# A change to a kernel

A Trainium2 kernel in Tile. Each change is traced through the code before it is run; then its result is given, and at the end why.

## The inputs

From the reference program:

~~~python
D_MODEL = 1024
BATCH = 1
SEQ = 2048
DEPTH = 1
GRID_W = 64
CTX_LEN = 256
RMS_EPS = 1e-6
N_BRANCH = 3
F_WIDTH = D_MODEL // 4
F_GROUPS = 4
F_GROUP_DIM = F_WIDTH // F_GROUPS
S5_WIDTH = D_MODEL // 4
S5_GROUP_DIM = 16
S5_GROUPS = S5_WIDTH // S5_GROUP_DIM
S5_STATE = 64
S5_DT_MIN = 1e-3
S5_DT_MAX = 1e-1
NA_WIDTH = D_MODEL // 2
NA_HEAD_DIM = 64
NA_HEADS = NA_WIDTH // NA_HEAD_DIM
NA_KH = 8
NA_KW = 16
D_FF = 4 * D_MODEL
OFF_S5 = F_WIDTH
OFF_Q = OFF_S5 + S5_WIDTH
OFF_K = OFF_Q + NA_WIDTH
OFF_V = OFF_K + NA_WIDTH
OFF_G = OFF_V + NA_WIDTH
IN_WIDTH = OFF_G + N_BRANCH * D_MODEL
kernel_name = "hybrid_fnet_s5_natten_diffusion_block"
~~~

The reference program's inputs, by name, type and shape:

~~~text
x: float32 [1, 2048, 1024]
c: float32 [1, 1024]
ctx: float32 [1, 256, 1024]
c_ctx: float32 [1024]
w_mod: float32 [1, 1024, 6144]
b_mod: float32 [1, 6144]
g_norm1: float32 [1, 1024]
g_norm2: float32 [1, 1024]
w_in: float32 [1, 1024, 5120]
w_br_a: float32 [1, 256, 1024]
w_br_b: float32 [1, 256, 1024]
w_br_c: float32 [1, 512, 1024]
w_out: float32 [1, 1024, 1024]
s5_lam_re: float32 [1, 2, 16, 64]
s5_lam_im: float32 [1, 2, 16, 64]
s5_log_dt: float32 [1, 2, 16]
s5_b_re: float32 [1, 2, 16, 64, 16]
s5_b_im: float32 [1, 2, 16, 64, 16]
s5_c_re: float32 [1, 2, 16, 16, 64]
s5_c_im: float32 [1, 2, 16, 16, 64]
s5_d: float32 [1, 16, 16]
s5_w_glu: float32 [1, 256, 256]
na_rpb: float32 [1, 8, 15, 31]
w_ff1: float32 [1, 1024, 4096]
w_ff2: float32 [1, 4096, 1024]
g_final: float32 [1024]
~~~

## The kernel

This version passes the check below. Parts that the changes do not touch are left out, as marked.

~~~python
import math
from contextlib import ExitStack
import numpy as np
import concourse.bass as bass
import concourse.tile as tile
from concourse import mybir
from concourse._compat import with_exitstack
from concourse.masks import make_identity
F32 = mybir.dt.float32
F32R = mybir.dt.float32r
I32 = mybir.dt.int32
AF = mybir.ActivationFunctionType
OP = mybir.AluOpType
AX = mybir.AxisListType
PSUM = bass.MemoryType.PSUM
DRAM = bass.MemoryType.DRAM
P = 128
D = 1024
KT = D // P
S = 2048
CTX = 256
HALF = 1024
NB = 512
FF = 4096
# ... lines 25 to 32 left out
def constants():
# ... lines 34 to 54 left out
    for g in range(2):
        s = slice(g * 64, g * 64 + 64)
# ... lines 57 to 79 left out
def f32(t):
    return t.bitcast(F32)
@with_exitstack
def block_kernel(ctx: ExitStack, tc: tile.TileContext, I, out, C, stages=None, taps=None):
# ... lines 84 to 86 left out
    pool = lambda name, bufs=1, **kw: tc.tile_pool(name=name, bufs=bufs, **kw)
    dram = ctx.enter_context(pool("dram", space=DRAM))
    ps = ctx.enter_context(pool("ps", space=PSUM))
    const = ctx.enter_context(pool("const"))
    def psum(tag, shape=(P, NB), dt=F32):
        return ps.tile(list(shape), dt, name="ps_" + tag, tag=tag, bufs=PSB[tag])
    ud = dram.tile([256, 8, 320], F32, name="ud")
    zd = dram.tile([P, 16, 256], F32, name="zd")
    qd = dram.tile([8, P, S], F32, name="qd")
    kd = dram.tile([512, S + CTX], F32, name="kd")
    vd = dram.tile([8, P, 18, 64], F32, name="vd")
    hxd = dram.tile([KT, 2, P, HALF], F32, name="hxd")
    gd = dram.tile([3 * D, S], F32, name="gd")
    fad = dram.tile([256, S], F32, name="fad")
    sbd = dram.tile([256, 8, 256], F32, name="sbd")
    ncd = dram.tile([512, S], F32, name="ncd")
    rsd = dram.tile([8, S], F32, name="rsd")
    rid = dram.tile([8, S], F32, name="rid")
    kkd = dram.tile([2, 16, 16, 8, 16], F32, name="kkd")
    s5g = dram.tile([256, 8, 256], F32, name="s5g")
    rpd = dram.tile([120, 64, P], F32, name="rpd")
    gtd = dram.tile([2, D], F32, name="gtd")
    lmd = dram.tile([P, 512], F32, name="lmd")
    ld = dram.tile([8, P, 2, 256], F32, name="ld")
# ... lines 111 to 116 stand in the diff
    make_identity(nc, ident)
    ones = const.tile([P, P], F32, name="ones")
    nc.gpsimd.memset(ones, 1.0)
    half_neg = const.tile([P, 16], F32, name="half_neg")
    nc.gpsimd.memset(half_neg, -0.5)
    with tc.high_priority():
        vrow = const.tile([80, P], F32, name="vrow")
        nc.sync.dma_start(vrow[0:8], I["c"].rearrange("o (k p) -> (o k) p", p=P))
        nc.sync.dma_start(vrow[8:16], I["c_ctx"].rearrange("(k p) -> k p", p=P))
        nc.scalar.dma_start(vrow[16:24], I["g_norm1"].rearrange("o (k p) -> (o k) p", p=P))
        nc.scalar.dma_start(vrow[24:32], I["g_norm2"].rearrange("o (k p) -> (o k) p", p=P))
        nc.scalar.dma_start(vrow[32:80], I["b_mod"].rearrange("o (k p) -> (o k) p", p=P))
        pt = psum("t")
        nc.tensor.transpose(pt[:, 0:80], vrow, ident[0:80, 0:80])
        vcol = const.tile([P, 80], F32, name="vcol")
        nc.vector.tensor_copy(vcol, pt[:, 0:80])
        th = const.tile([P, 16], F32, name="th")
        nc.scalar.activation(th, vcol[:, 0:16], AF.Tanh, scale=0.5)
        nc.vector.scalar_tensor_tensor(th, th, 1.0, vcol[:, 0:16], op0=OP.add, op1=OP.mult)
        scol = const.tile([P, KT, 2], F32, name="scol")
        nc.vector.tensor_scalar(scol.rearrange("p k s -> p s k"), th.rearrange("p (s k) -> p s k", s=2),
                                0.5, None, op0=OP.mult)
    g1c = vcol[:, 16:24]
    g2c = vcol[:, 24:32]
    def splitw(raw, hi, lo, hi_eng="act", lo_eng="dve"):
        if hi_eng == "act":
            nc.scalar.activation(hi, raw, AF.Copy)
        else:
# ... lines 145 to 154 stand in the diff
        nc.scalar.activation(junk, xt, AF.Square, accum_out=st[:, 0:1])
        nc.vector.tensor_scalar(st[:, 1:2], st[:, 0:1], 1.0 / n, 1e-6, op0=OP.mult, op1=OP.add)
        nc.gpsimd.tensor_tensor(st[:, 2:3], st[:, 1:2], half_neg[:, 0:1], op=OP.pow)
        return st[:, 2:3]
    def norm_group(sb, tiles, which, hx, c0):
        n = len(tiles) * P
        for k in range(KT):
            pt = psum("t")
            for i, t in enumerate(tiles):
                nc.tensor.transpose(pt[:, i * P:(i + 1) * P], t[:, k * P:(k + 1) * P], ident)
            tmp = sb.tile([P, NB], F32, name="tmpT", bufs=3)
            sc, sh = (t[k][:, which:which + 1] for t in (acol, bcol))
            if k % 2:
                nc.scalar.activation(tmp[:, :n], pt[:, :n], AF.Identity, scale=sc, bias=sh)
            else:
                nc.vector.tensor_scalar(tmp[:, :n], pt[:, :n], sc, sh, op0=OP.mult, op1=OP.add)
            hi, lo = (t[:, c0:c0 + n] for t in hx[k])
            nc.scalar.activation(hi, tmp[:, :n], AF.Copy)
            nc.vector.tensor_tensor(lo, tmp[:, :n], f32(hi), op=OP.subtract)
    wst = ctx.enter_context(ExitStack())
    wp = wst.enter_context(pool("wp"))
    ev = wst.enter_context(pool("ev"))
    loads = []
    def wunit(cols, lo_eng="dve"):
        raw = wp.tile([P, KT, P], F32, name="wraw", bufs=2)
        loads.append(nc.sync.dma_start(raw, cols.rearrange("(k p) c -> p k c", p=P)).ins)
        hi = wp.tile([P, KT, P], F32R, name="whi", bufs=2)
        lo = wp.tile([P, KT, P], F32R, name="wlo", bufs=2)
        splitw(raw, hi, lo, lo_eng=lo_eng)
        return hi, lo
    acol = [const.tile([P, 2], F32, name=f"acol{c}") for c in range(KT)]
    bcol = [const.tile([P, 2], F32, name=f"bcol{c}") for c in range(KT)]
    a2 = const.tile([P, KT], F32, name="a2")
    b2 = const.tile([P, KT], F32, name="b2")
    dcol = const.tile([P, 16], F32, name="dcol")
    on_dve = (2,5)
    def modulation(m1, c):
        wm = m1.tile([P, KT, 2, P], F32, name="wm", bufs=6)
        for s in range(2):
            lm = nc.sync.dma_start(wm[:, :, s], I["w_mod"][0, :, s * D + c * P:s * D + (c + 1) * P].rearrange(
                "(k p) n -> p k n", p=P))
        pt = psum("t")
        if c in on_dve:
            acc = m1.tile([P, 2, 256], F32, name="macc", bufs=2)
            for w in range(2):
                for k in range(KT):
# ... lines 201 to 205 left out
        else:
            po = psum("g")
            for k in range(KT):
                nc.tensor.matmul(po[0:2, 0:256], scol[:, k], wm[:, k].rearrange("p s n -> p (s n)"),
                                 start=k == 0, stop=k == KT - 1)
            row = m1.tile([2, 256], F32, name="mrow", bufs=2)
            nc.scalar.activation(row, po[0:2, 0:256], AF.Copy)
        for s, dst in ((0, bcol[c]), (1, acol[c])):
# ... lines 214 to 217 left out
            else:
                nc.tensor.transpose(pt[:, s * 2:s * 2 + 2], row[:, s * P:(s + 1) * P], ident[0:2, 0:2])
# ... lines 220 to 222 left out
    def hx_tiles(pl, w, nm):
        return [tuple(pl.tile([P, w], F32R, name=f"{nm}{e}{k}") for e in "hl") for k in range(KT)]
# ... lines 225 to 227 left out
    def reload():
        hx = hx_tiles(hxp, HALF, "hx")
        for k in range(KT):
# ... lines 231 to 233 left out
    def products(wh, wl, blocks, kouter):
        def one(pt, blk, k):
            c0, w, hx, tok = blk
            h, l = hx[k]
            mm3(pt[:, :w], wh[:, k], wl[:, k], h[:, c0:c0 + w], l[:, c0:c0 + w], k == 0, k == KT - 1)
        if kouter:
            pts = [psum("g") for _ in blocks]
            for k in range(KT):
                for pt, blk in zip(pts, blocks):
                    one(pt, blk, k)
            for pt, blk in zip(pts, blocks):
                yield pt, blk[1], blk[3]
        else:
            for blk in blocks:
                pt = psum("g")
                for k in range(KT):
                    one(pt, blk, k)
                yield pt, blk[1], blk[3]
    def of_half(hx, half):
        return [(b * NB, NB, hx, half * HALF + b * NB) for b in range(2)]
    def a_unit(kind, n, blocks, lo_eng="dve", kouter=False):
        off = {"f": 0, "u": 256, "q": 512, "k": 1024, "v": 1536}[kind] + n * P
        wh, wl = wunit(w_in[:, off:off + P], lo_eng)
        for pt, w, tok in products(wh, wl, blocks, kouter):
            o = pt[:, :w]
            if kind == "u":
                nch = w // 8
                t = ev.tile([P, 8, 64], F32, name="ev", bufs=3)
                nc.scalar.activation(t[:, :, :nch], o.rearrange("p (c t) -> p t c", t=8), AF.Copy)
# ... lines 263 to 265 left out
            elif kind == "k":
                t = ev.tile([P, NB], F32, name="ev", bufs=3)
                nc.scalar.activation(t[:, :w], o, AF.Copy)
                nc.scalar.dma_start(kd[n * P:(n + 1) * P, tok:tok + w], t[:, :w])
            elif kind == "q":
                qh = ev.tile([P, NB], F32R, name="ev", bufs=3)
                ql = ev.tile([P, NB], F32R, name="ev", bufs=3)
                nc.scalar.activation(qh, o, AF.Copy, scale=0.125)
                nc.vector.scalar_tensor_tensor(ql, o, 0.125, f32(qh), op0=OP.mult, op1=OP.subtract)
                for hh2 in range(2):
                    s = slice(hh2 * 64, hh2 * 64 + 64)
                    nc.scalar.dma_start(qd[2 * n + hh2, 0:64, tok:tok + w], f32(qh)[s])
                    nc.scalar.dma_start(qd[2 * n + hh2, 64:128, tok:tok + w], f32(ql)[s])
            else:
                t = ev.tile([P, NB], F32, name="ev", bufs=3)
                nc.scalar.activation(t[:, :w], o, AF.Copy)
                p2 = psum("o")
                for i in range(w // P):
                    nc.tensor.transpose(p2[:, i * P:(i + 1) * P], t[:, i * P:(i + 1) * P], ident)
                t2 = ev.tile([P, NB], F32, name="ev", bufs=3)
                nc.scalar.activation(t2[:, :w], p2[:, :w], AF.Copy)
                if kind == "f":
                    for i in range(w // P):
                        a = tok // P + i
                        nc.scalar.dma_start(
                            zd[a * 8:(a + 1) * 8, :, n * P:(n + 1) * P].rearrange("i j c -> j i c"),
                            t2[:, i * P:(i + 1) * P])
                else:
                    for hh2 in range(2):
                        nc.scalar.dma_start(
                            vd[2 * n + hh2, :, tok // P:(tok + w) // P, :],
                            t2[:, :w].rearrange("p (a h c) -> p h a c", h=2, c=64)[:, hh2])
    def gate(n, hx, half, kouter=False):
        wh, wl = wunit(w_in[:, 2048 + n * P:2048 + (n + 1) * P])
        for pt, w, tok in products(wh, wl, of_half(hx, half), kouter):
            t = ev.tile([P, NB], F32, name="ev", bufs=3)
            nc.scalar.activation(t, pt, AF.Tanh, scale=0.5)
            nc.scalar.dma_start(gd[n * P:(n + 1) * P, tok:tok + NB], t)
    with pool("pa", side="right") as pa:
        hx0 = hx_tiles(pa, HALF, "hxa")
        hc = hx_tiles(pa, CTX, "hc")
        def load(px, src, row0, nt, bufs=4):
            tiles = []
            for i in range(nt):
                xt = px.tile([P, D], F32, name="xt", bufs=bufs)
                nc.sync.dma_start(xt, src[0, row0 + i * P:row0 + (i + 1) * P, :])
                r = rms_tile(px, xt, D)
                nc.vector.tensor_scalar(xt, xt, r, None, op0=OP.mult)
                tiles.append(xt)
            return tiles
        with tc.high_priority(), pool("m1") as m1, pool("px", side="right") as px:
            for c in range(KT):
                lm = modulation(m1, c)
                if c == 4:
                    with tc.issue_after(lm):
                        t0 = load(px, I["x"], 0, 4, 8)
            with tc.issue_after(lm):
                t1 = load(px, I["x"], 512, 4, 8)
            norm_group(px, t0, 0, hx0, 0)
            norm_group(px, t1, 0, hx0, 512)
            norm_group(px, load(px, I["ctx"], 0, 2, 8), 1, hc, 0)
# ... lines 327 to 336 left out
        for _ in prep5:
# ... lines 338 to 340 left out
        hx1 = hx_tiles(hxp, HALF, "hx")
        with pool("px", side="right") as px:
            for c0 in (0, 512):
                norm_group(px, load(px, I["x"], HALF + c0, 4), 0, hx1, c0)
        m2s = ExitStack()
        m2 = m2s.enter_context(pool("m2"))
        for part in range(8):
            base = 2048 + part * NB
            acc = m2.tile([P, NB], F32, name="acc", bufs=1)
            for k in range(KT):
                wm = m2.tile([P, NB], F32, name="wm2", bufs=3)
                nc.sync.dma_start(wm, I["w_mod"][0, k * P:(k + 1) * P, base:base + NB])
# ... lines 353 to 356 left out
            if part in (0, 1, 6, 7):
                row = m2.tile([1, NB], F32, name="row", bufs=1)
                nc.sync.dma_start(row, I["b_mod"][:, base:base + NB])
                pt = psum("t")
# ... lines 361 to 363 left out
            else:
                pt = psum("t")
                for k in range(4):
                    nc.tensor.matmul(pt[:, k:k + 1], acc[:, k * P:(k + 1) * P], ones[:, 0:1], start=True, stop=True)
                h = slice(part % 2 * 4, part % 2 * 4 + 4)
                bm = vcol[:, 32 + base // P:36 + base // P]
                if part < 4:
                    nc.vector.tensor_tensor(b2[:, h], pt[:, 0:4], bm, op=OP.add)
# ... lines 372 to 376 left out
        pt = psum("t")
# ... lines 378 to 384 left out
        pt = psum("t")
# ... lines 386 to 409 left out
    with pool("gl", side="right") as gl:
        wr = gl.tile([P, 2, 256], F32, name="wgr")
        nc.sync.dma_start(wr, I["s5_w_glu"][0].rearrange("(k p) n -> p k n", p=P))
        wh = gl.tile([P, 2, 256], F32R, name="wgh")
        wl = gl.tile([P, 2, 256], F32R, name="wgl")
        splitw(wr, wh, wl)
        for b in range(4):
            t = slice(2 * b, 2 * b + 2)
            G = gl.tile([P, 2, 2, 256], F32, name="G", bufs=2)
# ... lines 419 to 446 left out
    for _ in m:
        pass
    if taps is not None:
        taps(dict(scratch, a2=a2, b2=b2, gtd=gtd))
def fourier(g, ft):
    nc, psum, mm3, C = g.nc, g.psum, g.mm3, g.C
    zd, fad, ident = g.zd, g.fad, g.ident
# ... lines 454 to 460 left out
    for ch in range(2):
        A = ft.tile([P, 2, 10, P], F32, name="ftA")
        for jj in range(8):
# ... lines 464 to 468 left out
            wh = ft.tile([P, 2, 256], F32R, name="fwh", bufs=2)
            wl = ft.tile([P, 2, 256], F32R, name="fwl", bufs=2)
# ... lines 471 to 482 left out
        def turn(n):
# ... lines 484 to 588 left out
    v.tensor_tensor(cs, c0, a, op=OP.mult)
    v.tensor_tensor(b, s0, m1, op=OP.mult)
    v.tensor_tensor(cs, cs, b, op=OP.subtract)
    v.tensor_tensor(cs, cs, sg, op=OP.mult)
def cmul(v, tmp, ore, oim, ar, ai, br, bi):
    v.tensor_tensor(ore, ar, br, op=OP.mult)
    v.tensor_tensor(tmp, ai, bi, op=OP.mult)
    v.tensor_tensor(ore, ore, tmp, op=OP.subtract)
    v.tensor_tensor(oim, ar, bi, op=OP.mult)
    v.tensor_tensor(tmp, ai, br, op=OP.mult)
    v.tensor_tensor(oim, oim, tmp, op=OP.add)
def cmul_neg(v, tmp, ore, oim, ar, ai, br, nbi):
    v.tensor_tensor(ore, ar, br, op=OP.mult)
    v.tensor_tensor(tmp, ai, nbi, op=OP.mult)
    v.tensor_tensor(ore, ore, tmp, op=OP.add)
    v.tensor_tensor(oim, ar, nbi, op=OP.mult)
    v.tensor_tensor(tmp, ai, br, op=OP.mult)
    v.tensor_tensor(oim, oim, tmp, op=OP.subtract)
def s5_prep(g):
    nc, tc, pool, psum, I = g.nc, g.tc, g.pool, g.psum, g.I
    ident, kkd, lmd, ld, cd, dcol = g.ident, g.kkd, g.lmd, g.ld, g.cd, g.dcol
    v = nc.vector
    with pool("s5") as sp:
# ... lines 612 to 615 left out
        with pool("s5p") as pp:
# ... lines 617 to 631 left out
            xr = pp.tile([P, 16], F32, name="xr")
# ... lines 633 to 638 left out
            cs = pp.tile([P, 16], F32, name="cs")
# ... lines 640 to 643 left out
            t0 = pp.tile([P, 16], F32, name="t0")
            t1 = pp.tile([P, 16], F32, name="t1")
# ... lines 646 to 702 left out
        with pool("s5x") as sx:
# ... lines 704 to 713 left out
            for d in range(2):
                X = sx.tile([P, 2, 8, 8, 16], F32, name="X", bufs=2)
# ... lines 716 to 738 left out
            for d in range(2):
                X = Xs[d]
# ... lines 741 to 752 left out
                for a in range(0, 8, 2):
# ... lines 754 to 758 left out
                    L = sx.tile([P, 2, 2, 2, 64], F32, name="L", bufs=2)
# ... lines 760 to 765 left out
def s5(g):
    nc, tc, pool, psum, mm3, I = g.nc, g.tc, g.pool, g.psum, g.mm3, g.I
    ud, sbd, s5g, lmd, ld, kmd, cd = g.ud, g.sbd, g.s5g, g.lmd, g.ld, g.kmd, g.cd
    ident, kkd, dcol = g.ident, g.kkd, g.dcol
    v = nc.vector
    NC5 = 288
    with pool("s5", side="right") as sp:
# ... lines 773 to 786 left out
        with pool("s5x", side="right") as sx, pool("s5k", side="right") as sk:
            U = load_u(sx, 0, 8)
            for a in range(8):
                Uh, Ul = split_u(sx, U, a)
                L = sx.tile([P, 2, 2, P], F32, name="L", bufs=2)
# ... lines 792 to 820 left out
        with pool("ft", side="right") as ft:
            fourier(g, ft)
            with pool("s5c", side="right") as sc:
                for d in range(2):
# ... lines 825 to 830 left out
                    st = -1 if d == 0 else 1
# ... lines 832 to 867 left out
        with pool("s5r", side="right") as sr:
            for aa in range(4):
                gt = sr.tile([P, 2, 2, 256], F32, name="gt", bufs=2)
                U = load_u(sr, 2 * aa, 2)
                for a2 in range(2):
                    a = aa * 2 + a2
                    Uh, Ul = split_u(sr, U, a2)
# ... lines 875 to 878 left out
                    g.splitw(CT, Ch, Cl)
# ... lines 880 to 883 left out
                    g.splitw(KM, kmh, kml)
                    HT = sr.tile([P, 2, 2, 256], F32, name="HT", bufs=2)
                    for h in range(2):
                        hs = slice(h * 64, h * 64 + 64)
                        for d in range(2):
                            w = slice(31, 287) if d == 0 else slice(1, 257)
                            for c in range(2):
                                src = Sx[hs, c, d * 8 + a, w]
                                if c == 0:
                                    v.tensor_copy(HT[0:64, d, h], src)
                                else:
                                    nc.scalar.activation(HT[64:128, d, h], src, AF.Copy)
                    Hh = sr.tile([P, 2, 2, 256], F32R, name="Hh", bufs=2)
                    Hl = sr.tile([P, 2, 2, 256], F32R, name="Hl", bufs=2)
                    g.splitw(HT, Hh, Hl)
                    pt = psum("s")
                    for h in range(2):
                        o = pt[:, h * 256:(h + 1) * 256]
                        mm3(o, kmh[:, h], kml[:, h], Uh[:, h, 32:288], Ul[:, h, 32:288], True, False)
                        for d in range(2):
                            mm3(o, Ch[:, d, h], Cl[:, d, h], Hh[:, d, h], Hl[:, d, h], False, d == 1)
                    w = sr.tile([P, NB], F32, name="gw", bufs=2)
                    nc.scalar.activation(w, pt, AF.Square)
                    v.tensor_scalar(w, w, 0.044715, 1.0, op0=OP.mult, op1=OP.add)
                    v.tensor_tensor(w, pt, w, op=OP.mult)
                    nc.scalar.activation(w, w, AF.Tanh, scale=math.sqrt(2.0 / math.pi))
                    v.scalar_tensor_tensor(gt[:, a2].rearrange("p h c -> p (h c)"), w, 1.0, pt,
                                           op0=OP.add, op1=OP.mult)
                for t in range(8):
                    nc.scalar.dma_start(
                        s5g[aa * 64:(aa + 1) * 64, t, :].rearrange("(a n) c -> n a c", n=16),
                        gt[t * 16:(t + 1) * 16].rearrange("p a h c -> p (a h) c"))
def attention(g):
    nc, tc, pool, psum, mm3, I, C = g.nc, g.tc, g.pool, g.psum, g.mm3, g.I, g.C
    ident, qd, kd, vd, ncd, rsd, rid, rpd = g.ident, g.qd, g.kd, g.vd, g.ncd, g.rsd, g.rid, g.rpd
    v = nc.vector
    w_in = g.w_in
    LAG, NST = 12, 18
    with pool("at", side="right") as at:
# ... lines 923 to 926 left out
        def table(h):
            bt = at.tile([P, 23, 64], F32, name="bt", bufs=2)
            for j in range(2):
                t1 = at.tile([P, 7, 64], F32, name="t1", tag="kraw", bufs=2)
                for e in range(2):
                    nc.sync.dma_start(t1[e * 64:(e + 1) * 64],
                                      bap(rpd, (h * 15 + 1 - e + 7 * j) * 64 * P + 63, [[P - 1, 64], [64 * P, 7], [1, 64]]))
                v.tensor_tensor(bt[:, 7 * j:7 * j + 7], t1, cmask[:, None, :].to_broadcast([P, 7, 64]), op=OP.add)
# ... lines 935 to 938 left out
        def chunk(h, c):
            n = 512 if c < 4 else CTX
            raw = at.tile([P, NB], F32, name="kraw", bufs=2)
            for e in range(2):
                nc.sync.dma_start(raw[e * 64:(e + 1) * 64, :n], kd[h * 64:(h + 1) * 64, c * 512:c * 512 + n])
            nt = n // P
            sfx, bufs = ("", 4) if c < 4 else ("x", 2)
            kk = at.tile([P, n], F32R, name="kk" + sfx, bufs=bufs)
            nc.scalar.activation(kk, raw[:, :n], AF.Copy)
            nc.gpsimd.tensor_tensor(kk[64:128], raw[64:128, :n], f32(kk)[64:128], op=OP.subtract)
            vr = at.tile([P, 4, 64], F32, name="vr", bufs=2)
            nc.sync.dma_start(vr[:, :nt], vd[h, :, 4 * c:4 * c + nt, :])
            vh = at.tile([P, nt, 65], F32R, name="vh" + sfx, bufs=bufs)
            vl = at.tile([P, nt, 64], F32R, name="vl" + sfx, bufs=bufs)
            nc.gpsimd.memset(f32(vh)[:, :, 64:65], 1.0)
            nc.scalar.activation(vh[:, :, 0:64], vr[:, :nt], AF.Copy)
            nc.gpsimd.tensor_tensor(vl, vr[:, :nt], f32(vh)[:, :, 0:64], op=OP.subtract)
            return kk, vh, vl
        def rows_of(a, q):
            rr = []
            for r in range(8 * q, 8 * q + 8):
                rs = min(max(r - 4, 0), 24)
                if rs <= 2 * a + 1 and rs + 8 > 2 * a:
                    rr.append(r)
            return rr
        def scores(h, q, bt, ck, X):
# ... lines 965 to 969 left out
            for a in [16] + list(range(16)) + [17]:
                if a >= 16:
                    pieces.append((a, 0, NB, 0, NB, None))
                    continue
                rr = rows_of(a, q)
                if rr:
# ... lines 976 to 979 left out
                    pieces.append((a, c0, c1, p0, p1, rr))
            M = at.tile([P, NB], F32, name="mx", bufs=2)
            tiles = []
            for (a, c0, c1, p0, p1, rr) in [pieces[0], pieces[-1]] + pieces[1:-1]:
                kk, vh, vl = ck(a // 4)
                j = a % 4
                pt = psum("s")
                o = pt[:, p0:p1]
                for i in range(2):
                    nc.tensor.matmul(o, kk[:, j * P:(j + 1) * P], qs[:, i, p0:p1], start=i == 0, stop=i == 1)
                st = at.tile([P, NB], F32, name="st", bufs=NST)
                if rr is None:
                    nc.scalar.activation(st, pt, AF.Copy)
                else:
                    segs = []
                    for r in rr:
# ... lines 996 to 1000 left out
                        else:
                            segs.append([r, 1, ed, b])
                    for r, n, ed, b in segs:
                        s = slice((r - 8 * q) * 64, (r - 8 * q + n) * 64)
                        v.tensor_tensor(st[:, s], pt[:, s], bt[:, b:b + n].rearrange("p a b -> p (a b)"), op=OP.add)
                if a == 16:
                    s0 = st
                elif a == 17:
                    v.tensor_tensor(M, s0, st, op=OP.max)
                else:
                    v.tensor_tensor(M[:, c0:c1], M[:, c0:c1], st[:, c0:c1], op=OP.max)
                tiles.append((a, c0, c1, p0, p1, st, vh, vl, j))
                yield
            pt = psum("t")
            for i in range(4):
                nc.tensor.transpose(pt[:, i * P:(i + 1) * P], M[:, i * P:(i + 1) * P], ident)
            mc = at.tile([P, 4], F32, name="mc", bufs=2)
            v.tensor_reduce(mc, pt.rearrange("p (a b) -> p a b", a=4), axis=AX.X, op=OP.max)
            mb = psum("t")
            for i in range(4):
                nc.tensor.transpose(mb[:, i * P:(i + 1) * P], mc[:, i:i + 1].to_broadcast([P, P]), ident)
            X["mb"], X["tiles"] = mb, [tiles[0]] + tiles[2:] + [tiles[1]]
        def values(h, q, X):
            mb, tiles = X["mb"], X["tiles"]
            po = psum("o")
            late = []
            for n, (a, c0, c1, p0, p1, st, vh, vl, j) in enumerate(tiles):
                v.tensor_tensor(st[:, c0:c1], st[:, c0:c1], mb[:, c0:c1], op=OP.subtract)
                nc.scalar.activation(st[:, c0:c1], st[:, c0:c1], AF.Exp)
# ... lines 1030 to 1035 left out
                nc.scalar.activation(ph[:, c0:c1], st[:, c0:c1], AF.Copy)
                e = nc.gpsimd if n < len(tiles) - 1 else v
                e.tensor_tensor(pl[:, c0:c1], st[:, c0:c1], f32(ph)[:, c0:c1], op=OP.subtract)
                late.append((po[0:65, p0:p1], vh[:, j], pl[:, p0:p1]))
                nc.tensor.matmul(po[0:65, p0:p1], vh[:, j], ph[:, p0:p1], start=n == 0, stop=False)
                last = nc.tensor.matmul(po[0:64, p0:p1], vl[:, j], ph[:, p0:p1], start=False, stop=False)
                if n >= 1:
                    o, l, r = late.pop(0)
                    last = nc.tensor.matmul(o, l, r, start=False, stop=False)
                yield last
            o, l, r = late.pop(0)
            nc.tensor.matmul(o, l, r, start=False, stop=True)
            ot = at.tile([P, NB], F32, name="ot", bufs=1)
            nc.scalar.activation(ot[0:65], po[0:65], AF.Copy)
            nc.scalar.dma_start(ncd[h * 64:(h + 1) * 64, q * NB:(q + 1) * NB], ot[0:64])
            nc.scalar.dma_start(rsd[h:h + 1, q * NB:(q + 1) * NB], ot[64:65])
        def all_scores():
# ... lines 1053 to 1055 left out
            for h in range(8):
# ... lines 1057 to 1061 left out
                for q in range(4):
                    if q == 3:
                        ck(3)
                        nxt = begin(h + 1) if h < 7 else None
                    X = {}
                    made.append((h, q, X))
                    yield from scores(h, q, bt, ck, X)
        def all_values():
            while made:
                h, q, X = made.pop(0)
                yield from values(h, q, X)
                if q == 3:
                    r = at.tile([P, 16], F32, name="rs", bufs=2)
                    nc.sync.dma_start(r, rsd[h].rearrange("(p n) -> p n", n=16))
                    v.reciprocal(r, r)
                    nc.sync.dma_start(rid[h].rearrange("(p n) -> p n", n=16), r)
        made = []
        sgen, vgen = all_scores(), all_values()
        for _ in range(LAG):
            next(sgen)
        while True:
            a = next(sgen, 0)
            b = next(vgen, 0)
            if a == 0 and b == 0:
                break
def merge_mlp(g):
# ... lines 1088 to 1094 stand in the diff
        return (ml if tag in ("A2", "B1", "B2") else mr).tile(list(shape), dt, name="pg" + tag, tag=tag,
                                                                  bufs=BUFS[tag])
    def small(shape=(P, NB), dt=F32):
        return page("T", shape, dt)
    def rms(xt):
        junk = mr.tile([P, D], mybir.dt.bfloat16, name="junk")
        st = mr.tile([P, 4], F32, name="st", bufs=8)
        nc.scalar.activation(junk, xt, AF.Square, accum_out=st[:, 0:1])
        v.tensor_scalar(st[:, 1:2], st[:, 0:1], 1.0 / D, 1e-6, op0=OP.mult, op1=OP.add)
        nc.gpsimd.tensor_tensor(st[:, 2:3], st[:, 1:2], g.half_neg[:, 0:1], op=OP.pow)
        return st[:, 2:3]
    def branches(t0, b, br):
        tok = t0 + b * NB
        for k in range(KT):
            raw = small()
            p = page("A2" if b else "A1")
            r = slice((k % 2) * P, (k % 2 + 1) * P)
            if k in (2, 3):
                nc.sync.dma_start(raw.rearrange("p (t c) -> p t c", t=8), sbd[r, :, tok // 8:tok // 8 + 64])
                nc.scalar.activation(p[:, 0], raw, AF.Copy, scale=0.25)
                v.scalar_tensor_tensor(p[:, 1], raw, 0.25, f32(p)[:, 0], op0=OP.mult, op1=OP.subtract)
            else:
                if k < 2:
                    nc.sync.dma_start(raw, fad[r, tok:tok + NB])
                else:
                    nc.sync.dma_start(raw, ncd[(k - 4) * P:(k - 3) * P, tok:tok + NB])
                    rb = small()
                    for e in range(2):
                        nc.sync.dma_start(rb[e * 64:(e + 1) * 64],
                                          bap(rid, (2 * (k - 4) + e) * S + tok, [[0, 64], [1, NB]]))
                    v.tensor_tensor(raw, raw, rb, op=OP.mult)
                g.splitw(raw, p[:, 0], p[:, 1])
            br[b, k] = p
    def merged(t0, br):
        parts = ((0, 2, "w_br_a"), (2, 4, "w_br_b"), (4, 8, "w_br_c"))
        mp, got = {}, {}
        for d, b in [(0, 0), (1, 0), (0, 1), (1, 1)] + [(d, b) for d in range(2, KT) for b in range(2)]:
            if d not in got:
                raw = page("R", (P, KT, P), F32)
                for k0, k1, nm in parts:
                    nc.sync.dma_start(raw[:, k0:k1], I[nm][0, :, d * P:(d + 1) * P].rearrange("(k p) c -> p k c", p=P))
                wh = page("W", (P, KT, P))
                wl = page("W", (P, KT, P))
                g.splitw(raw, wh, wl)
                gts = []
                for i in range(3):
                    t = page("X", (P, HALF), F32)
                    nc.sync.dma_start(t, gd[i * D + d * P:i * D + (d + 1) * P, t0:t0 + HALF])
                    gts.append(t)
                got[d] = wh, wl, gts
            wh, wl, gts = got[d]
            acc = None
            for i, (k0, k1, _) in enumerate(parts):
                gt = gts[i][:, b * NB:(b + 1) * NB]
                pt = psum("gst"[i])
                for k in range(k0, k1):
                    mm3(pt, wh[:, k], wl[:, k], br[b, k][:, 0], br[b, k][:, 1], k == k0, k == k1 - 1)
                if i == 1:
                    o = gt.rearrange("p (c t) -> p c t", t=8)
                    v.scalar_tensor_tensor(o, o, 1.0, pt.rearrange("p (t c) -> p c t", t=8), op0=OP.add, op1=OP.mult)
                else:
                    v.scalar_tensor_tensor(gt, gt, 1.0, pt, op0=OP.add, op1=OP.mult)
                if acc is not None:
                    nc.gpsimd.tensor_tensor(acc, acc, gt, op=OP.add)
                else:
                    acc = gt
            p = page("B1" if d < 4 else "B2")
            nc.scalar.activation(p[:, 0], acc, AF.Copy, scale=0.5)
            v.scalar_tensor_tensor(p[:, 1], acc, 0.5, f32(p)[:, 0], op0=OP.mult, op1=OP.subtract)
# ... lines 1164 to 1170 stand in the diff
            nc.sync.dma_start(g1, bap(gtd, n * NB, [[0, P], [1, NB]]))
            wo = []
            for kk in range(KT // 2):
                raw = page("R", dt=F32)
                nc.sync.dma_start(raw, I["w_out"][0, kk * 256:(kk + 1) * 256, cs].rearrange("(k p) c -> p k c", p=P))
                v.tensor_tensor(raw, raw, g1[:, None, :].to_broadcast([P, 2, NB]), op=OP.mult)
                for i in range(2):
                    p = page("A2" if n else "A1")
                    g.splitw(raw[:, i], p[:, 0], p[:, 1])
                    wo.append(p)
            for a in range(8):
                if n == 0:
                    xt = page("X", (P, D), F32)
                    nc.sync.dma_start(xt, I["x"][0, t0 + a * P:t0 + (a + 1) * P, :])
                    x2.append(xt)
                pt = psum("gs"[a % 2])
                ts = slice((a % 4) * P, (a % 4 + 1) * P)
                for k in range(KT):
                    m = mp[a // 4, k]
                    mm3(pt, m[:, 0, ts], m[:, 1, ts], wo[k][:, 0], wo[k][:, 1], k == 0, k == KT - 1)
                v.tensor_tensor(x2[a][:, cs], pt, x2[a][:, cs], op=OP.add)
                if n == 1 and a % 4 == 3:
                    b = a // 4
                    tiles = []
                    for aa in range(4 * b, 4 * b + 4):
# ... lines 1196 to 1263 stand in the diff
    ml = g.ctx.enter_context(pool("ml"))
    gt2 = ml.tile([P, D], F32, name="gt2")
    nc.sync.dma_start(gt2, bap(gtd, D, [[0, P], [1, D]]))
    branches(HALF, 1, br)
    def ahead():
        for b in range(2):
# ... lines 1270 to 1277 stand in the diff
def kernel(**inputs):
    import concourse.bacc as bacc
    from concourse.bass_utils import run_bass_kernel_spmd
    nc = bacc.Bacc("TRN2", target_bir_lowering=False, num_devices=1)
    arrays, I, C = {}, {}, {}
    for name in _INS:
        a = np.ascontiguousarray(inputs[name])
        arrays[f"in_{name}_dram"] = a
        I[name] = nc.dram_tensor(f"in_{name}_dram", a.shape, mybir.dt.from_np(a.dtype), kind="ExternalInput").ap()
    for name, a in constants().items():
        arrays[f"const_{name}_dram"] = a
        C[name] = nc.dram_tensor(f"const_{name}_dram", a.shape, F32, kind="ExternalInput").ap()
    out = nc.dram_tensor("out_0_dram", (1, S, D), F32, kind="ExternalOutput").ap()
    with tile.TileContext(nc, schedule_with_timeline_sim=True) as tc:
        block_kernel(tc, I, out, C)
    r = run_bass_kernel_spmd(nc, [arrays], core_ids=[0])
    return r.results[0]["out_0_dram"]
~~~

## The check

Each version is built for the chip and then run in the instruction-level simulator with its race detector on. The run must end, and the outputs must be finite and agree with the reference within bounds. A version can fail by a data race, a semaphore race, a deadlock, NaN or inf, wrong values, a read of memory that it has not written, or a refusal by the build. The simulator fills memory that was never written with NaN and refuses most reads of bytes that still belong to an earlier tile. Tile gives a tile its slot at its first write; tiles of one tag take their slots in the order in which the code first writes them, while other ready work may be reordered; a deadlock over slots is found when the kernel is built.

## Change 1, to the kernel above

~~~diff
--- before.py
+++ after.py
@@ -111,6 +111,8 @@
     w1d = dram.tile([2, P, 16, 256], F32, name="w1d")
     kmd = dram.tile([8, P, 256], F32, name="kmd")
     cd = dram.tile([8, P, 2, 2, P], F32, name="cd")
+    x2d = dram.tile([2, KT, P, D], F32, name="x2d")
+    hcd = [dram.tile([7, 16, P, NB], F32, name=f"hcd{t}") for t in range(2)]
     scratch = dict(ud=ud, zd=zd, qd=qd, kd=kd, vd=vd, gd=gd, fad=fad, sbd=sbd, ncd=ncd, rid=rid)
     w_in = I["w_in"][0]
     ident = const.tile([P, P], F32, name="ident")
@@ -145,10 +147,10 @@
             nc.vector.tensor_copy(hi, raw)
         e = nc.vector if lo_eng == "dve" else nc.gpsimd
         e.tensor_tensor(lo, raw, f32(hi), op=OP.subtract)
-    def mm3(out_, lh, ll, rh, rl, first, last):
-        nc.tensor.matmul(out_, lh, rh, start=first, stop=False)
-        nc.tensor.matmul(out_, lh, rl, start=False, stop=False)
-        nc.tensor.matmul(out_, ll, rh, start=False, stop=last)
+    def mm3(out_, lh, ll, rh, rl, first, last, more=False):
+        nc.tensor.matmul(out_, lh, rh, start=first, stop=False, skip_group_check=more)
+        nc.tensor.matmul(out_, lh, rl, start=False, stop=False, skip_group_check=more)
+        nc.tensor.matmul(out_, ll, rh, start=False, stop=last, skip_group_check=more)
     def rms_tile(sb, xt, n):
         junk = sb.tile([P, D], mybir.dt.bfloat16, name="junk", bufs=1)
         st = sb.tile([P, 4], F32, name="st", bufs=4)
@@ -1088,7 +1090,6 @@
     nc, tc, pool, psum, mm3, I = g.nc, g.tc, g.pool, g.psum, g.mm3, g.I
     ident, gd, fad, sbd, ncd, rid, out, gtd = g.ident, g.gd, g.fad, g.sbd, g.ncd, g.rid, g.out, g.gtd
     v = nc.vector
-    G = 2
     BUFS = dict(A1=8, A2=8, B1=8, B2=8, X=8, W=4, R=2, T=7)
     mr = g.ctx.enter_context(pool("mr", side="right"))
     def page(tag, shape=(P, 2, NB), dt=F32R):
@@ -1164,7 +1165,12 @@
             mp[b, d] = p
         return mp
     def projected(t0, mp):
-        x2, h2 = [], {}
+        x2, TW, blk = [], {}, {}
+        def factor(j, k, src, tag):
+            p = page(tag)
+            nc.scalar.activation(p[:, 0], src, AF.Copy)
+            v.tensor_tensor(p[:, 1], src, f32(p)[:, 0], op=OP.subtract)
+            TW[j, k] = p
         for n in range(2):
             cs = slice(n * NB, (n + 1) * NB)
             g1 = small()
@@ -1196,68 +1202,189 @@
                         r = rms(x2[aa])
                         xn = page("B1", (P, D), F32)
                         v.tensor_scalar(xn, x2[aa], r, None, op0=OP.mult)
+                        nc.scalar.dma_start(g.x2d[t0 // HALF, aa], x2[aa])
                         tiles.append(xn)
-                    for k in range(KT):
-                        pt = psum("t")
-                        for i, t in enumerate(tiles):
-                            nc.tensor.transpose(pt[:, i * P:(i + 1) * P], t[:, k * P:(k + 1) * P], ident)
-                        tmp = small()
-                        nc.scalar.activation(tmp, pt, AF.Identity, scale=g.a2[:, k:k + 1], bias=g.b2[:, k:k + 1])
-                        p = page("A2" if b else "A1")
-                        v.tensor_copy(p[:, 0], tmp)
-                        v.tensor_tensor(p[:, 1], tmp, f32(p)[:, 0], op=OP.subtract)
-                        h2[b, k] = p
-        return x2, h2
-    def mlp(t0, x2, h2, ahead):
-        for f0 in range(0, FF // P, G):
-            hid, w2s = [], []
-            for f in range(f0, f0 + G):
-                raw = page("R", (P, KT, P), F32)
-                nc.sync.dma_start(raw, I["w_ff1"][0, :, f * P:(f + 1) * P].rearrange("(k p) c -> p k c", p=P))
-                wh = page("W", (P, KT, P))
-                wl = page("W", (P, KT, P))
-                g.splitw(raw, wh, wl)
-                hb = []
-                for b in range(2):
-                    pt = psum("g")
-                    for k in range(KT):
-                        mm3(pt, wh[:, k], wl[:, k], h2[b, k][:, 0], h2[b, k][:, 1], k == 0, k == KT - 1)
-                    r = small()
-                    nc.scalar.activation(r, pt, AF.Relu)
-                    nc.scalar.activation(r, r, AF.Square)
-                    p = page("B1")
-                    g.splitw(r, p[:, 0], p[:, 1])
-                    hb.append(p)
-                hid.append(hb)
-                raw = page("R", (P, D), F32)
-                nc.sync.dma_start(raw, I["w_ff2"][0, f * P:(f + 1) * P, :])
-                v.tensor_tensor(raw, raw, gt2, op=OP.mult)
-                vh = page("B2", (P, D))
-                vl = page("B2", (P, D))
-                g.splitw(raw, vh, vl)
-                w2s.append((vh, vl))
-            last = f0 + G == FF // P
+                    for kk in range(4):
+                        blk[b, kk] = page("B2", dt=F32)
+                        for i, k in enumerate((kk, kk + 4)):
+                            pt = psum("t")
+                            for q, t in enumerate(tiles):
+                                nc.tensor.transpose(pt[:, q * P:(q + 1) * P], t[:, k * P:(k + 1) * P], ident)
+                            nc.scalar.activation(blk[b, kk][:, i], pt, AF.Identity, scale=g.a2[:, k:k + 1],
+                                                 bias=g.b2[:, k:k + 1])
+                        if b == 0:
+                            factor(0, kk, blk[0, kk][:, 0], "A1")
+                            factor(1, kk, blk[0, kk][:, 1], "A1")
+                        else:
+                            t1, t2 = small(), small()
+                            nc.gpsimd.tensor_tensor(t1, blk[1, kk][:, 0], blk[0, kk][:, 0], op=OP.subtract)
+                            v.tensor_tensor(t2, blk[1, kk][:, 1], t1, op=OP.subtract)
+                            factor(2, kk, t2, "A2")
+                            factor(3, kk, t1, "A2")
+        for kk in range(4):
+            t1, t2 = small(), small()
+            nc.gpsimd.tensor_tensor(t1, blk[1, kk][:, 1], blk[1, kk][:, 0], op=OP.subtract)
+            factor(4, kk, t1, "B1")
+            factor(5, kk, blk[1, kk][:, 1], "B1")
+            nc.gpsimd.tensor_tensor(t2, blk[0, kk][:, 1], blk[0, kk][:, 0], op=OP.subtract)
+            nc.gpsimd.tensor_tensor(t2, t2, t1, op=OP.subtract)
+            factor(6, kk, t2, "B2")
+        return TW
+    ORDER = (0, 1, 2, 3, 4, 5, 6)
+    CHAIN = ((0, True), (1, True), (0, False), (2, True), (0, False), (2, False), (0, False))
+    def hidden(t0, TW):
+        hcd = g.hcd[t0 // HALF]
+        def prepare(q):
+            raw = []
+            for kh in range(2):
+                r = page("X", (P, 4, 2, P), F32)
+                nc.sync.dma_start(r.rearrange("p k f c -> p k (f c)"),
+                                  I["w_ff1"][0, kh * 512:(kh + 1) * 512, q * 256:(q + 1) * 256].rearrange(
+                                      "(k p) c -> p k c", p=P))
+                raw.append(r)
+            a11, a21, a12, a22 = (raw[kh][:, :, f] for kh in range(2) for f in range(2))
+            s12, s34 = (page("B2", (P, 2, 4, P), F32) for _ in range(2))
+            v.tensor_tensor(s12[:, 0], a21, a22, op=OP.add)
+            v.tensor_tensor(s12[:, 1], s12[:, 0], a11, op=OP.subtract)
+            v.tensor_tensor(s34[:, 0], a11, a21, op=OP.subtract)
+            v.tensor_tensor(s34[:, 1], a12, s12[:, 1], op=OP.subtract)
+            return a11, a12, s12[:, 1], s12[:, 0], s34[:, 0], s34[:, 1], a22
+        def finish(q, j, pt, c):
+            if j in (0, 2, 3):
+                c[j] = small()
+                nc.scalar.activation(c[j], pt, AF.Copy)
+                return
+            if j == 6:
+                o = small()
+                nc.scalar.activation(o, pt, AF.Relu)
+            else:
+                o = c.pop({1: 0, 4: 3, 5: 2}[j])
+                v.tensor_tensor(o, o, pt, op=OP.add)
+                nc.scalar.activation(o, o, AF.Relu)
+            nc.scalar.activation(o, o, AF.Square)
+            p = nc.gpsimd
+            if j == 1:
+                c["11"] = o
+                nc.scalar.dma_start(hcd[0, q], o)
+            elif j == 4:
+                c["22"] = o
+                nc.scalar.dma_start(hcd[6, q], o)
+            elif j == 5:
+                s12, s34 = (page("R", dt=F32) for _ in range(2))
+                p.tensor_tensor(s12[:, 1], o, c["22"], op=OP.add)
+                p.tensor_tensor(s12[:, 0], s12[:, 1], c["11"], op=OP.subtract)
+                p.tensor_tensor(s34[:, 0], c["11"], o, op=OP.subtract)
+                nc.scalar.dma_start(hcd[2:4, q].rearrange("j p n -> p j n"), s12)
+                c["s"] = s12, s34
+            else:
+                s12, s34 = c["s"]
+                nc.scalar.dma_start(hcd[1, q], o)
+                p.tensor_tensor(s34[:, 1], o, s12[:, 0], op=OP.subtract)
+                nc.scalar.dma_start(hcd[4:6, q].rearrange("j p n -> p j n"), s34)
+        steps = [(q, j) for q in range(2) for j in range(2)] + [(q, j) for q in range(2) for j in range(2, 7)]
+        steps += [(q, j) for q in range(2, 16) for j in range(7)]
+        srcs, bank, cs = {}, {}, {}
+        for q, j in steps:
+            if j == 0:
+                srcs[q], bank[q], cs[q] = prepare(q), {}, {}
+            b, new = CHAIN[j]
+            p = page("W", (P, 2, 4, P))
+            nc.scalar.activation(p[:, 0], srcs[q][j], AF.Copy)
+            v.tensor_tensor(p[:, 1], srcs[q][j], f32(p)[:, 0], op=OP.subtract)
+            if new:
+                bank[q][b] = psum("sgt"[b])
+            pt = bank[q][b]
+            for k in range(4):
+                t = TW[j, k]
+                mm3(pt, p[:, 0, k], p[:, 1, k], t[:, 0], t[:, 1], new and k == 0, k == 3, not new)
+            finish(q, j, pt, cs[q])
+    def mlp(t0, ahead):
+        hcd = g.hcd[t0 // HALF]
+        y = [page("X", (P, D), F32) for _ in range(8)]
+        halves = [slice(n * NB, (n + 1) * NB) for n in range(2)]
+        def split(src, tag):
+            out = []
+            for s in src:
+                h, l = page(tag), page(tag)
+                nc.scalar.activation(h, s, AF.Copy)
+                v.tensor_tensor(l, s, f32(h), op=OP.subtract)
+                out.append((h, l))
+            return out
+        for q in range(4):
+            w = {}
+            for kk, n in ((0, 0), (1, 0), (0, 1), (1, 1)):
+                w[kk, n] = []
+                for h in range(2):
+                    r = page("A1", dt=F32)
+                    f0 = (8 * q + 4 * h) * P
+                    nc.sync.dma_start(r, I["w_ff2"][0, f0:f0 + 4 * P, halves[n]].rearrange(
+                        "(a k p) c -> k p a c", k=2, p=P)[kk])
+                    w[kk, n].append(r)
+            src = {0: w[0, 0], 1: w[1, 0]}
+            last = q == 3
             if last:
-                gf = page("B1", (P, D), F32)
+                gf = page("R", (P, D), F32)
                 nc.sync.dma_start(gf, bap(I["g_final"], 0, [[0, P], [1, D]]))
-                ahead()
-            for a in range(8):
-                ts = slice((a % 4) * P, (a % 4 + 1) * P)
-                for n in range(2):
-                    cs = slice(n * NB, (n + 1) * NB)
-                    pt = psum("st"[n])
-                    for i in range(G):
-                        hp = hid[i][a // 4]
-                        mm3(pt, hp[:, 0, ts], hp[:, 1, ts], w2s[i][0][:, cs], w2s[i][1][:, cs], i == 0, i == G - 1)
-                    v.tensor_tensor(x2[a][:, cs], pt, x2[a][:, cs], op=OP.add)
-                if last:
-                    r = rms(x2[a])
-                    if t0 and a < 4:
-                        nc.scalar.activation(x2[a], x2[a], AF.Copy, scale=r)
-                        nc.gpsimd.tensor_tensor(x2[a], x2[a], gf, op=OP.mult)
+            bank = {}
+            for j in range(7):
+                hs = []
+                for h in range(2):
+                    r = page("B2", dt=F32)
+                    nc.sync.dma_start(r, hcd[ORDER[j], 4 * q + 2 * h:4 * q + 2 * h + 2].rearrange("a p n -> p a n"))
+                    hs.append(r)
+                if j == 2:
+                    t1 = [page("W", dt=F32) for _ in range(2)]
+                    t2 = [page("W", dt=F32) for _ in range(2)]
+                    for h in range(2):
+                        v.tensor_tensor(t1[h], w[0, 1][h], w[0, 0][h], op=OP.subtract)
+                        v.tensor_tensor(t2[h], w[1, 1][h], t1[h], op=OP.subtract)
+                    src[2], src[3] = t2, t1
+                if j == 4:
+                    for h in range(2):
+                        nc.gpsimd.tensor_tensor(w[0, 1][h], w[1, 1][h], w[0, 1][h], op=OP.subtract)
+                    src[4], src[5] = w[0, 1], w[1, 1]
+                    for h in range(2):
+                        nc.gpsimd.tensor_tensor(w[1, 0][h], w[1, 0][h], t2[h], op=OP.subtract)
+                    src[6] = w[1, 0]
+                L = split(hs, "B1")
+                R = split(src[j], "A2")
+                if last and j == 6:
+                    ahead()
+                b, new = CHAIN[j]
+                if new:
+                    bank[b] = [psum(c) for c in ("ggtt", "ssso")[(q + (b > 0)) % 2]]
+                rb, cn = ((0, 0), (0, 0), (0, 1), (1, 1), (1, 1), (0, 1), (1, 0))[j]
+                def product(i, k):
+                    h, z = k // 2, k % 2
+                    ts = slice(i * P, (i + 1) * P)
+                    mm3(bank[b][i], L[h][0][:, z, ts], L[h][1][:, z, ts], R[h][0][:, z], R[h][1][:, z],
+                        new and k == 0, k == 3, not new)
+                def evict(i):
+                    o = y[4 * rb + i][:, halves[cn]]
+                    if q == 0 and j in (0, 2, 3, 6):
+                        nc.scalar.activation(o, bank[b][i], AF.Copy)
                     else:
-                        v.scalar_tensor_tensor(x2[a], x2[a], r, gf, op0=OP.mult, op1=OP.mult)
-                    nc.scalar.dma_start(out[0, t0 + a * P:t0 + (a + 1) * P, :], x2[a])
+                        v.tensor_tensor(o, bank[b][i], o, op=OP.add)
+                if last and j == 6:
+                    for i in range(4):
+                        for k in range(4):
+                            product(i, k)
+                        evict(i)
+                else:
+                    for k in range(4):
+                        for i in range(4):
+                            product(i, k)
+                    for i in range(4):
+                        evict(i)
+                if last and j >= 5:
+                    for a in range(4 * (j - 5), 4 * (j - 4)):
+                        xr = page("B2", (P, D), F32)
+                        nc.sync.dma_start(xr, g.x2d[t0 // HALF, a])
+                        v.tensor_tensor(y[a], y[a], gt2, op=OP.mult)
+                        v.tensor_tensor(y[a], y[a], xr, op=OP.add)
+                        r = rms(y[a])
+                        v.scalar_tensor_tensor(y[a], y[a], r, gf, op0=OP.mult, op1=OP.mult)
+                        nc.scalar.dma_start(out[0, t0 + a * P:t0 + (a + 1) * P, :], y[a])
     br = {}
     branches(HALF, 0, br)
     yield
@@ -1270,8 +1397,8 @@
             branches(0, b, br)
     for t0, f in ((HALF, ahead), (0, lambda: None)):
         mp = merged(t0, br)
-        x2, h2 = projected(t0, mp)
-        mlp(t0, x2, h2, f)
+        hidden(t0, projected(t0, mp))
+        mlp(t0, f)
 _INS = ["x", "c", "ctx", "c_ctx", "w_mod", "b_mod", "g_norm1", "g_norm2", "w_in", "w_br_a", "w_br_b", "w_br_c",
         "w_out", "s5_lam_re", "s5_lam_im", "s5_log_dt", "s5_b_re", "s5_b_im", "s5_c_re", "s5_c_im", "s5_d",
         "s5_w_glu", "na_rpb", "w_ff1", "w_ff2", "g_final"]
~~~

### Trace

1. Hunks in order.
 - DRAM tiles `x2d` [2,8,128,1024] and `hcd` (two of [7,16,128,512]) are added.
 - `mm3` gains `more`, passed as `skip_group_check`.
 - `G` goes from `merge_mlp`; `BUFS` is unchanged.
 - `projected` gains `factor`, `TW`, `blk`, on tags A1, A2, B1, B2 and T.
 - New `hidden` uses X, B2, W, T, R and PSUM s, g, t.
 - `mlp` is rewritten on X, A1, A2, B1, B2, W, R and PSUM g, t, s, o.
 - The driver calls `hidden(t0, projected(t0, mp))`, then `mlp(t0, f)`.

2. DRAM tiles. `hcd[0,q]` and `hcd[6,q]` are written at j=1 and 4, `hcd[2:4,q]` at j=5, and `hcd[1,q]` and `hcd[4:6,q]` at j=6. All seven planes for q=0..15 are therefore written before `mlp` reads `hcd[ORDER[j], ...]`. `x2d[.,aa]` is written for aa=0..7 in `projected`. They are Tile tiles, so the dependencies between the scalar-queue write and the sync-queue read are generated. The construction of `g` is in left-out lines; whether `g.x2d` resolves cannot be read here.

3. Is the first factorisation right? With raws in kh, f order, a11,a21,a12,a22 is W1 transposed: rows f, columns k. B11=`blk[0][:,0]`, B21=`blk[0][:,1]`, B12=`blk[1][:,0]`, B22=`blk[1][:,1]`.
 - Left factors by j: a11, a12, S2, S1, S3, S4, a22, where S1=a21+a22, S2=S1-a11, S3=a11-a21 and S4=a12-S2.
 - Right factors: B11, B21, T2=B22-(B12-B11), T1, T3=B22-B12, B22, and (B21-B11)-(B22-B12).
 - Chain 0 gives M1, then M1+M6, then +M7, then the last product with its sign already in the factor. Chain 2 gives M5, then +M3.
 - `finish`: j=1 is c0+M2 = C11. j=4 is c3+(M1+M6+M7) = C22. j=5 is c2+(M5+M3) = C12. j=6 is C21.
 These are the Winograd forms with correct signs.

4. The second product takes tokens as rows, so its A11=C11, A12=C21, A21=C12, A22=C22. At j=5, `s12[:,1]` = C12+C22 = S1, `s12[:,0]` = S1-C11 = S2 and `s34[:,0]` = C11-C12 = S3. At j=6, `s34[:,1]` = C21-S2 = S4. Planes 0..6 thus hold A11, A12, S2, S1, S3, S4, A22, as `ORDER` expects. Weights: the view `(a k p) c -> k p a c` with f0=(8q+4h)*128 puts chunk 256*(4q+2h+a) beside `hcd` rows 4q+2h+a. `src[2..6]` are T2, T1, w11-w01, w11 and w10-T2, so T4 again has its sign turned.

5. Output quadrants: (0,0),(0,0),(0,1),(1,1),(1,1),(0,1),(1,0). Block (0,1) gets M1+M6 at j=2 and M5+M3 at j=5; (1,1) gets M5 at j=3 and M1+M6+M7 at j=4. At q=0 the copying j's 0,2,3,6 are exactly the first touch of each quadrant, so no add reads unwritten `y`. At q=3, rows 0..3 finish at j=5 and rows 4..7 at j=6, which matches `range(4 * (j - 5), 4 * (j - 4))`. The final x2 + gt2*y, then rms and gf, equals the old sum.

6. Accumulation resumed after a read. At j=0 the first matmul has start; k=3 has stop; ACT reads; j=2 then adds with start=False. The Trainium skill's PSUM page states that `last_mm` has no observable effect and that bits last until the next `first_mm` over that bank and quadrant. Each psum tile is [128,512] F32, a full bank, and stays allocated until j=6, so no other start clears it. The engine-read against PE-write pair on the bank is ordered by Tile's bank dependencies.

7. PSUM slots. In `hidden`, q=0 and q=1 overlap: two s live, and g and t short-lived. In `mlp` at q=0, chain 0 takes g,g,t,t and chain 1 takes s,s,s,o; chain 2 takes s,s,s,o again after j=1 is evicted. At q=1 the roles swap: chain 0 wants s,s,s,o, free after q=0's j=5, and chain 1 wants g,g,t,t, free after q=0's j=6. This needs three s, one o, two g, two t: eight banks. `PSB` is in a left-out line, so the s count stays unchecked.

8. Slots in `projected`. At n=1, a=3 four `xn` take B1 slots of `mp[0,0..3]` and `blk[0,*]` the B2 slots of `mp[0,4..7]`, all last read at a=3. A1 factors use slots of the n=0 `wo`. At a=7 `mp[1,*]` gives the next four of each, and A2 is free of the n=1 `wo`. Final loop: for kk=0 the two `blk` tiles are last read by `t1`, factor 5 and `t2`, all before factor 6 asks for B2. No cycle appears; eight B1 then hold TW 4 and 5, and four B2 hold TW 6.

9. Slots in `hidden`. B2: four TW plus two per q, and q=0 and q=1 give exactly eight. `prepare(2)` follows the last use of q=0. X: two per q after the eight `x2` pages, which end with their `x2d` stores. R: s12 and s34 of q=0 end at j=6 before q=1's j=5. T: q0 c0, q1 c0, q0 c2, q0 c3, q0 o make five of seven. W: one per step out of four. Every page is 4096 bytes or less, as its tag already was.

10. Slots in `mlp`. A1 holds eight w pages per q; W holds t1,t1,t2,t2, exactly four; A2 and B1 take four per j. `y` takes all eight X, after the raws, written 0..3 then 4..7. B2 around the end: two hs at j=5, four xr, two hs: eight.

11. Could `ahead()` block? It stands after the split of j=6 but before its products. Its A1 pages need w pages whose last reader, `split(src[6])`, is already emitted. Its eight A2 pages need the four pages of j=6's R, released only by products written later in the code. Those products need only L, R and bank 0, all written or claimed before `ahead()`, and nothing in them waits on the branch pages. Ready PE work may pass the waiting ACT and DVE writes, so there is no circular wait.

12. Operand legality. GpSimd operands `t1`, `t2`, `w`, `c["11"]` and `s12` are all SBUF. DVE adds take one PSUM input. Matmul operands are F32R pages written by ACT copy or DVE subtract; shapes are [128,128] by [128,512]. In-place `w[0,1] = w[1,1] - w[0,1]` comes after t1 reads it and is tracked. Closures `product` and `evict` are called within the same trip, so bindings are current.

13. Weighing. The algebra, first writes and tag counts all close on printed lines. The riskiest new access is the resumed accumulation after a stop, closed by the tile keeping its bank from `if new:` to j=6, with no other start. Remaining doubt lies in the unseen `PSB` and `g`. The forecast is a pass.

Verdict before the run: it passes the check (chance of passing: 81 in 100).

### Result

The version passed the check. It also gave the right result on a Trainium2 chip.

## Why change 1 passed

A near version deadlocked:

~~~text
DeadlockException: Deadlock detected!
Tile pgR_21828 (needed by I-21829, InstDMACopy from kernel.py::1136) is waiting for a slot of tag 'R' of pool 'mr' (bufs=2); all of that tag's slots are held by pgR_21049, pgR_21779.
Tile ps_s_19669 (needed by I-19673, InstMatmult from kernel.py::151) is waiting for a slot of tag 's' of pool 'ps' (bufs=3); all of that tag's slots are held by ps_s_19437, ps_s_19438, ps_s_19439.
Tile ps_o_19672 (needed by I-19682, InstMatmult from kernel.py::151) is waiting for a slot of tag 'o' of pool 'ps' (bufs=1); all of that tag's slots are held by ps_o_19440.
[cut]
~~~

From that version to this one:

~~~diff
--- before.py
+++ after.py
@@ -1222,9 +1222,12 @@
                             factor(2, kk, t2, "A2")
                             factor(3, kk, t1, "A2")
-                            nc.gpsimd.tensor_tensor(t1, blk[1, kk][:, 1], blk[1, kk][:, 0], op=OP.subtract)
-                            nc.gpsimd.tensor_tensor(t2, blk[0, kk][:, 1], t2, op=OP.subtract)
-                            factor(4, kk, t1, "B1")
-                            factor(5, kk, blk[1, kk][:, 1], "B1")
-                            factor(6, kk, t2, "B2")
+        for kk in range(4):
+            t1, t2 = small(), small()
+            nc.gpsimd.tensor_tensor(t1, blk[1, kk][:, 1], blk[1, kk][:, 0], op=OP.subtract)
+            factor(4, kk, t1, "B1")
+            factor(5, kk, blk[1, kk][:, 1], "B1")
+            nc.gpsimd.tensor_tensor(t2, blk[0, kk][:, 1], blk[0, kk][:, 0], op=OP.subtract)
+            nc.gpsimd.tensor_tensor(t2, t2, t1, op=OP.subtract)
+            factor(6, kk, t2, "B2")
         return TW
     ORDER = (0, 1, 2, 3, 4, 5, 6)
@@ -1299,8 +1302,4 @@
         hcd = g.hcd[t0 // HALF]
         y = [page("X", (P, D), F32) for _ in range(8)]
-        turn = [0]
-        def banks():
-            turn[0] ^= 1
-            return [psum(c) for c in ("ggtt", "ssso")[turn[0]]]
         halves = [slice(n * NB, (n + 1) * NB) for n in range(2)]
         def split(src, tag):
@@ -1354,5 +1353,5 @@
                 b, new = CHAIN[j]
                 if new:
-                    bank[b] = banks()
+                    bank[b] = [psum(c) for c in ("ggtt", "ssso")[(q + (b > 0)) % 2]]
                 rb, cn = ((0, 0), (0, 0), (0, 1), (1, 1), (1, 1), (0, 1), (1, 0))[j]
                 def product(i, k):
~~~

The easiest place to break is PSUM in `mlp`. CHAIN opens banks at j=0 (chain 0), j=1 (chain 1) and j=3 (chain 2). Chain 0 is resumed at j=2, 4 and 6, so its four tiles must live to the last eviction of j=6. The line that keeps this right is `("ggtt", "ssso")[(q + (b > 0)) % 2]`: chain 0 takes one set, while chains 1 and 2 share the other in turn.

The near version drew sets with `turn[0] ^= 1`, three times per q. At q=0 that gives "ssso" to chain 0, "ggtt" to chain 1 and "ssso" again to chain 2. At j=3 it asks for banks held until j=6, and j=6 cannot come first: j=4's eviction adds onto what j=3's eviction copies into quadrant (1, 1), and j=6's products resume the banks that j=4's eviction reads. The message fits: ps_s_19437, 19438, 19439 and ps_o_19440 hold every slot of `s` and `o`, and ps_s_19669 and ps_o_19672 wait. The ids bear out that the two groups are chain 0 and chain 2: 19669 is 232 after 19437, and 232 tiles and instructions are made from chain 0's first bank at j=0 to chain 2's first at j=3. The other hunk of the diff, which moves factors 4 to 6 in `projected`, does not touch the tags `s` and `o`. The R wait is likely downstream: gf's page and one later weight page hold both slots.

The slot rule comes from the message and from Tile's tags: a tag's tiles wait when all its bufs are held.

The trace in hindsight. Step 7 decided it: the two sets swap by q and chains 1 and 2 follow one another. Step 6 says a tile "stays allocated until j=6", and step 13 "from `if new:` to j=6". That holds for chain 0 only: chain 2 runs from j=3 and ends after j=5, and chain 1 ends after j=1. Step 13 ranks resumed accumulation as the riskiest place; the near run shows the bank set was. The message settles part of the doubt about `PSB`: s has 3 bufs and o has 1; g and t stay unprinted. The pass settles that `g.x2d` and `g.hcd` resolve, which steps 2 and 13 left open on unprinted lines.

To carry over. When accumulators stay open across several steps and draw PSUM tags by turn, list each one's first write and last read, and check that no new group asks for a tag set whose holder ends later.
